# Base count of the gather and scatter completion semaphores between TensorE, ScalarE and VectorE in the routed-expert loop

A Trainium2 kernel in raw Bass, reviewed for correctness before it was run.

## The reference

~~~python
import jax, jax.numpy as jnp
from jax import lax
import numpy as np
D_MODEL = 1024
BATCH = 1
SEQ = 128
DEPTH = 2
DEC_BATCH = 1
DEC_SEQ = 256
PAST_LEN = 128
GRID_W = 64
N_MIX = (DEPTH + 1) // 2
N_CONV = DEPTH // 2
MLA_HEADS = 8
MLA_NOPE = 64
MLA_ROPE = 32
MLA_V = 64
Q_LORA = 384
KV_LORA = 256
ROPE_BASE = 10000.0
Q_BLOCK = 128
RET_HEADS = 8
RET_DK = 64
RET_DV = 64
RET_CHUNK = 128
EVEN_SPLITS = (Q_LORA, KV_LORA, MLA_ROPE, RET_HEADS * RET_DK, RET_HEADS * RET_DK,
               RET_HEADS * RET_DV, RET_HEADS * RET_DV)
IN_EVEN = sum(EVEN_SPLITS)
MIX_WIDTH = MLA_HEADS * MLA_V + RET_HEADS * RET_DV
CONV_W = 3
D_FF = 2816
N_EXPERTS = 8
TOP_K = 2
D_FF_EXPERT = 2816
ALPHA = (2.0 * DEPTH) ** 0.25
BETA = (8.0 * DEPTH) ** -0.25
kernel_name = 'hybrid_mla_retention_shortconv_diffusion_step'
def _layer_norm(x, g, b, eps=1e-5):
    xf = x.astype(jnp.float32)
    mu = jnp.mean(xf, -1, keepdims=True)
    var = jnp.mean(jnp.square(xf - mu), -1, keepdims=True)
    y = (xf - mu) * lax.rsqrt(var + eps)
    return (y * g.astype(jnp.float32) + b.astype(jnp.float32)).astype(x.dtype)
def _rms_norm(x, g, eps=1e-6):
    xf = x.astype(jnp.float32)
    y = xf * lax.rsqrt(jnp.mean(jnp.square(xf), -1, keepdims=True) + eps)
    return (y * g.astype(jnp.float32)).astype(x.dtype)
def _head_norm(x, eps=1e-5):
    xf = x.astype(jnp.float32)
    mu = jnp.mean(xf, -1, keepdims=True)
    var = jnp.mean(jnp.square(xf - mu), -1, keepdims=True)
    return (xf - mu) * lax.rsqrt(var + eps)
def _rope(x, cos, sin):
    xf = x.astype(jnp.float32)
    x1, x2 = xf[..., 0::2], xf[..., 1::2]
    out = jnp.stack([x1 * cos - x2 * sin, x1 * sin + x2 * cos], axis=-1)
    return out.reshape(x.shape).astype(x.dtype)
def _axial_angles(n_tok):
    rows = n_tok // GRID_W
    r, col = jnp.meshgrid(jnp.arange(rows, dtype=jnp.float32), jnp.arange(GRID_W, dtype=jnp.float32),
                          indexing='ij')
    r = r.reshape(-1)
    col = col.reshape(-1)
    n_freq = MLA_ROPE // 4
    freqs = 1.0 / (ROPE_BASE ** (jnp.arange(n_freq, dtype=jnp.float32) / n_freq))
    ang = jnp.concatenate([r[:, None] * freqs, col[:, None] * freqs], axis=-1)
    return jnp.cos(ang), jnp.sin(ang)
def _ret_angles(n_tok):
    theta = 1.0 / (10000.0 ** jnp.linspace(0.0, 1.0, RET_DK // 2, dtype=jnp.float32))
    ang = jnp.arange(n_tok, dtype=jnp.float32)[:, None] * theta
    return jnp.cos(ang), jnp.sin(ang)
def _split(x, sizes):
    idx = np.cumsum(np.array(sizes))[:-1].tolist()
    return jnp.split(x, idx, axis=-1)
def _modulation(cond, w_mod, b_mod):
    m = jax.nn.silu(cond) @ w_mod + b_mod
    return jnp.split(m[:, None, :], 6, axis=-1)
def _modulate(x, shift, scale):
    return x * (1.0 + scale) + shift
def _attention(q, k, v):
    B, Tq, H, dq = q.shape
    dv = v.shape[-1]
    nb = Tq // Q_BLOCK
    scale = dq ** -0.5
    qb = q.reshape(B, nb, Q_BLOCK, H, dq).transpose(1, 0, 2, 3, 4)
    def one_block(qblk):
        s = jnp.einsum('bqhd,bkhd->bhqk', qblk, k).astype(jnp.float32) * scale
        p = jax.nn.softmax(s, axis=-1).astype(v.dtype)
        return jnp.einsum('bhqk,bkhd->bqhd', p, v)
    out = lax.map(one_block, qb)
    return out.transpose(1, 0, 2, 3, 4).reshape(B, Tq, H, dv)
def _retention_scan(q, k, v, log_gamma, s0):
    B, T, H, _ = q.shape
    dv = v.shape[-1]
    C = RET_CHUNK
    n = T // C
    idx = jnp.arange(C, dtype=jnp.float32)
    diff = idx[:, None] - idx[None, :]
    decay_mat = jnp.where(diff >= 0, jnp.exp(jnp.maximum(diff, 0.0) * log_gamma[:, None, None]), 0.0)
    q_decay = jnp.exp((idx + 1.0) * log_gamma[:, None])
    k_decay = jnp.exp((C - 1.0 - idx) * log_gamma[:, None])
    c_decay = jnp.exp(C * log_gamma)
    def to_chunks(a):
        return a.astype(jnp.float32).reshape(B, n, C, H, a.shape[-1]).transpose(1, 0, 3, 2, 4)
    def step(S, qkv):
        qc, kc, vc = qkv
        scores = jnp.einsum('bhid,bhjd->bhij', qc, kc) * decay_mat
        inner = jnp.einsum('bhij,bhjv->bhiv', scores, vc)
        cross = jnp.einsum('bhid,bhdv->bhiv', qc, S) * q_decay[None, :, :, None]
        S = S * c_decay[None, :, None, None] + jnp.einsum('bhjd,bhjv->bhdv', kc * k_decay[None, :, :, None], vc)
        return S, inner + cross
    S_fin, out = lax.scan(step, s0.astype(jnp.float32), (to_chunks(q), to_chunks(k), to_chunks(v)))
    out = out.transpose(1, 0, 3, 2, 4).reshape(B, T, H, dv)
    return out, S_fin
def _retention(rq, rk, rv, rg, lg_f, lg_b, s0_f, s0_b):
    B, T = rq.shape[:2]
    yf, sf = _retention_scan(rq, rk, rv, lg_f, s0_f)
    yb, sb = _retention_scan(jnp.flip(rq, 1), jnp.flip(rk, 1), jnp.flip(rv, 1), lg_b, s0_b)
    y = _head_norm(yf + jnp.flip(yb, 1)).reshape(B, T, RET_HEADS * RET_DV).astype(rv.dtype)
    return y * jax.nn.silu(rg), sf.astype(rv.dtype), sb.astype(rv.dtype)
def _even_project(h, w_in, q_a_gain, kv_a_gain, w_q_b):
    B, T, _ = h.shape
    q_a, kv_a, k_pe, rq, rk, rv, rg = _split(h @ w_in, EVEN_SPLITS)
    q = (_rms_norm(q_a, q_a_gain) @ w_q_b).reshape(B, T, MLA_HEADS, MLA_NOPE + MLA_ROPE)
    ckv = _rms_norm(kv_a, kv_a_gain)
    rq = rq.reshape(B, T, RET_HEADS, RET_DK)
    rk = rk.reshape(B, T, RET_HEADS, RET_DK) * (RET_DK ** -0.5)
    rv = rv.reshape(B, T, RET_HEADS, RET_DV)
    return q, ckv, k_pe, rq, rk, rv, rg
def _mla_kv(ckv, k_pe, w_kv_b):
    B, T, _ = ckv.shape
    kv = (ckv @ w_kv_b).reshape(B, T, MLA_HEADS, MLA_NOPE + MLA_V)
    k_nope, v = kv[..., :MLA_NOPE], kv[..., MLA_NOPE:]
    k = jnp.concatenate([k_nope, jnp.broadcast_to(k_pe[:, :, None, :], (B, T, MLA_HEADS, MLA_ROPE))], axis=-1)
    return k, v
def _mix_context(h, w_in, q_a_gain, kv_a_gain, w_q_b, w_kv_b, lg_f, lg_b, w_out):
    B, L, _ = h.shape
    q, ckv, k_pe, rq, rk, rv, rg = _even_project(h, w_in, q_a_gain, kv_a_gain, w_q_b)
    k, v = _mla_kv(ckv, k_pe, w_kv_b)
    attn = _attention(q, k, v)
    zeros = jnp.zeros((B, RET_HEADS, RET_DK, RET_DV), jnp.float32)
    ret, sf, sb = _retention(rq, rk, rv, rg, lg_f, lg_b, zeros, zeros)
    y = jnp.concatenate([attn.reshape(B, L, MLA_HEADS * MLA_V), ret], axis=-1) @ w_out
    return y, ckv, k_pe, sf, sb
def _mix_latent(h, ckv_c, kpe_c, sf0, sb0, rope_cs, ret_cs, w_in, q_a_gain, kv_a_gain, w_q_b, w_kv_b,
                lg_f, lg_b, w_out):
    B, T, _ = h.shape
    q, ckv, k_pe, rq, rk, rv, rg = _even_project(h, w_in, q_a_gain, kv_a_gain, w_q_b)
    cos, sin = rope_cs
    q = jnp.concatenate([q[..., :MLA_NOPE], _rope(q[..., MLA_NOPE:], cos[:, None, :], sin[:, None, :])], axis=-1)
    k_pe = _rope(k_pe, cos, sin)
    k_l, v_l = _mla_kv(ckv, k_pe, w_kv_b)
    k_c, v_c = _mla_kv(ckv_c, kpe_c, w_kv_b)
    attn = _attention(q, jnp.concatenate([k_c, k_l], axis=1), jnp.concatenate([v_c, v_l], axis=1))
    rcos, rsin = ret_cs
    rq = _rope(rq, rcos[:, None, :], rsin[:, None, :])
    rk = _rope(rk, rcos[:, None, :], rsin[:, None, :])
    ret, _, _ = _retention(rq, rk, rv, rg, lg_f, lg_b, sf0, sb0)
    return jnp.concatenate([attn.reshape(B, T, MLA_HEADS * MLA_V), ret], axis=-1) @ w_out
def _short_conv(h, w_in, conv_w, w_out):
    b_gate, c_gate, u = jnp.split(h @ w_in, 3, axis=-1)
    z = c_gate * u
    zp = jnp.pad(z, ((0, 0), (1, 1), (0, 0)))
    y = zp[:, :-2] * conv_w[0] + zp[:, 1:-1] * conv_w[1] + zp[:, 2:] * conv_w[2]
    return (b_gate * y) @ w_out
def _swiglu(h, w_gate, w_up, w_down):
    return (jax.nn.silu(h @ w_gate) * (h @ w_up)) @ w_down
def _moe(h, router_w, router_b, exp_gate, exp_up, exp_down):
    logits = (h @ router_w).astype(jnp.float32) + router_b.astype(jnp.float32)
    top_val, top_idx = lax.top_k(logits, TOP_K)
    wts = jax.nn.softmax(top_val, axis=-1)
    combine = jnp.sum(jax.nn.one_hot(top_idx, N_EXPERTS, dtype=jnp.float32) * wts[..., None], axis=-2)
    combine = combine.astype(h.dtype)
    y = jnp.zeros_like(h)
    for e in range(N_EXPERTS):
        y = y + combine[..., e:e + 1] * _swiglu(h, exp_gate[e], exp_up[e], exp_down[e])
    return y
def setup_inputs(seed: int = 0) -> dict:
    key = jax.random.key(seed)
    ks = jax.random.split(key, 32)
    f32 = jnp.float32
    D = D_MODEL
    def nrm(i, shape, scale):
        return jax.random.normal(ks[i], shape, f32) * scale
    heads = np.arange(RET_HEADS, dtype=np.float32)
    decay_logit = jnp.asarray(np.log(2.0 ** (5.0 + heads) - 1.0), dtype=f32)
    return {
        'x_prompt': nrm(0, (BATCH, SEQ, D), 1.0),
        'x_sample': nrm(1, (DEC_BATCH, DEC_SEQ, D), 1.0),
        'c': nrm(2, (DEC_BATCH, D), 1.0),
        'cache_ckv': nrm(3, (DEC_BATCH, N_MIX, PAST_LEN, KV_LORA), 1.0),
        'cache_kpe': nrm(4, (DEC_BATCH, N_MIX, PAST_LEN, MLA_ROPE), 1.0),
        'state_ret_fwd': nrm(5, (DEC_BATCH, N_MIX, RET_HEADS, RET_DK, RET_DV), 0.5),
        'state_ret_bwd': nrm(6, (DEC_BATCH, N_MIX, RET_HEADS, RET_DK, RET_DV), 0.5),
        'c_ctx': nrm(7, (D,), 1.0),
        'w_mod': nrm(8, (DEPTH, D, 6 * D), D ** -0.5),
        'b_mod': nrm(9, (DEPTH, 6 * D), 0.02),
        'ln_g': 1.0 + nrm(10, (DEPTH, 2, D), 0.02),
        'ln_b': nrm(11, (DEPTH, 2, D), 0.02),
        'w_in_mix': nrm(12, (N_MIX, D, IN_EVEN), D ** -0.5),
        'q_a_gain': 1.0 + nrm(13, (N_MIX, Q_LORA), 0.02),
        'kv_a_gain': 1.0 + nrm(14, (N_MIX, KV_LORA), 0.02),
        'w_q_b': nrm(15, (N_MIX, Q_LORA, MLA_HEADS * (MLA_NOPE + MLA_ROPE)), Q_LORA ** -0.5),
        'w_kv_b': nrm(16, (N_MIX, KV_LORA, MLA_HEADS * (MLA_NOPE + MLA_V)), KV_LORA ** -0.5),
        'ret_decay_fwd': decay_logit[None, :] + nrm(17, (N_MIX, RET_HEADS), 0.1),
        'ret_decay_bwd': decay_logit[None, :] + nrm(18, (N_MIX, RET_HEADS), 0.1),
        'w_out_mix': nrm(19, (N_MIX, MIX_WIDTH, D), BETA * MIX_WIDTH ** -0.5),
        'w_in_conv': nrm(20, (N_CONV, D, 3 * D), D ** -0.5),
        'conv_w': nrm(21, (N_CONV, CONV_W, D), CONV_W ** -0.5),
        'w_out_conv': nrm(22, (N_CONV, D, D), BETA * D ** -0.5),
        'ffn_gate': nrm(23, (N_MIX, D, D_FF), D ** -0.5),
        'ffn_up': nrm(24, (N_MIX, D, D_FF), D ** -0.5),
        'ffn_down': nrm(25, (N_MIX, D_FF, D), BETA * D_FF ** -0.5),
        'router_w': nrm(26, (N_CONV, D, N_EXPERTS), D ** -0.5),
        'router_b': nrm(27, (N_CONV, N_EXPERTS), 0.01),
        'exp_gate': nrm(28, (N_CONV, N_EXPERTS, D, D_FF_EXPERT), D ** -0.5),
        'exp_up': nrm(29, (N_CONV, N_EXPERTS, D, D_FF_EXPERT), D ** -0.5),
        'exp_down': nrm(30, (N_CONV, N_EXPERTS, D_FF_EXPERT, D), BETA * D_FF_EXPERT ** -0.5),
    }
def reference(x_prompt, x_sample, c, cache_ckv, cache_kpe, state_ret_fwd, state_ret_bwd,
              c_ctx, w_mod, b_mod, ln_g, ln_b,
              w_in_mix, q_a_gain, kv_a_gain, w_q_b, w_kv_b, ret_decay_fwd, ret_decay_bwd, w_out_mix,
              w_in_conv, conv_w, w_out_conv,
              ffn_gate, ffn_up, ffn_down,
              router_w, router_b, exp_gate, exp_up, exp_down):
    n_lat = x_sample.shape[1]
    rope_cs = _axial_angles(n_lat)
    ret_cs = _ret_angles(n_lat)
    xp, xs = x_prompt, x_sample
    ckv_new, kpe_new, sf_new, sb_new = [], [], [], []
    for layer in range(DEPTH):
        j = layer // 2
        mp = _modulation(c_ctx[None], w_mod[layer], b_mod[layer])
        ms = _modulation(c, w_mod[layer], b_mod[layer])
        hp = _modulate(xp, mp[0], mp[1])
        hs = _modulate(xs, ms[0], ms[1])
        if layer % 2 == 0:
            lg_f = jax.nn.log_sigmoid(ret_decay_fwd[j].astype(jnp.float32))
            lg_b = jax.nn.log_sigmoid(ret_decay_bwd[j].astype(jnp.float32))
            yp, ckv, kpe, sf, sb = _mix_context(hp, w_in_mix[j], q_a_gain[j], kv_a_gain[j], w_q_b[j],
                                                w_kv_b[j], lg_f, lg_b, w_out_mix[j])
            ys = _mix_latent(hs, cache_ckv[:, j], cache_kpe[:, j], state_ret_fwd[:, j], state_ret_bwd[:, j],
                             rope_cs, ret_cs, w_in_mix[j], q_a_gain[j], kv_a_gain[j], w_q_b[j], w_kv_b[j],
                             lg_f, lg_b, w_out_mix[j])
            ckv_new.append(ckv)
            kpe_new.append(kpe)
            sf_new.append(sf)
            sb_new.append(sb)
        else:
            yp = _short_conv(hp, w_in_conv[j], conv_w[j], w_out_conv[j])
            ys = _short_conv(hs, w_in_conv[j], conv_w[j], w_out_conv[j])
        xp = _layer_norm(ALPHA * xp + mp[2] * yp, ln_g[layer, 0], ln_b[layer, 0])
        xs = _layer_norm(ALPHA * xs + ms[2] * ys, ln_g[layer, 0], ln_b[layer, 0])
        hp = _modulate(xp, mp[3], mp[4])
        hs = _modulate(xs, ms[3], ms[4])
        if layer % 2 == 0:
            fp = _swiglu(hp, ffn_gate[j], ffn_up[j], ffn_down[j])
            fs = _swiglu(hs, ffn_gate[j], ffn_up[j], ffn_down[j])
        else:
            fp = _moe(hp, router_w[j], router_b[j], exp_gate[j], exp_up[j], exp_down[j])
            fs = _moe(hs, router_w[j], router_b[j], exp_gate[j], exp_up[j], exp_down[j])
        xp = _layer_norm(ALPHA * xp + mp[5] * fp, ln_g[layer, 1], ln_b[layer, 1])
        xs = _layer_norm(ALPHA * xs + ms[5] * fs, ln_g[layer, 1], ln_b[layer, 1])
    new_ckv = jnp.stack(ckv_new, axis=1)
    new_kpe = jnp.stack(kpe_new, axis=1)
    new_ret_fwd = jnp.stack(sf_new, axis=1)
    new_ret_bwd = jnp.stack(sb_new, axis=1)
    return (xp, xs, new_ckv, new_kpe, new_ret_fwd, new_ret_bwd)
_drawn_inputs = setup_inputs
def setup_inputs(seed=0):
    import zlib
    import numpy as np
    out = dict(_drawn_inputs(seed))
    spreads = {}
    factors = {'cache_ckv': 4.302,
     'cache_kpe': 6.37,
     'state_ret_fwd': 3.557,
     'state_ret_bwd': 3.571,
     'q_a_gain': 8.0,
     'kv_a_gain': 2.914,
     'router_b': 6.16}
    for name, (base, spread) in spreads.items():
        noise = np.random.default_rng([zlib.crc32(name.encode()), seed]).standard_normal(out[name].shape)
        drawn = base * np.exp(spread * noise) if base else spread * noise
        out[name] = __import__('jax').numpy.asarray(drawn.astype(out[name].dtype))
    for name, factor in factors.items():
        out[name] = (out[name] * factor).astype(out[name].dtype)
    return out
~~~

## The kernel before

This version passed the check below.

Parts that the change does not touch are left out, as marked.

~~~python
from contextlib import ExitStack
import numpy as np
import concourse.bass as bass
from concourse import mybir
from concourse.bass import ds
F32 = mybir.dt.float32
F32R = mybir.dt.float32r
I32 = mybir.dt.int32
ALU = mybir.AluOpType
ACT = mybir.ActivationFunctionType
AX = mybir.AxisListType.X
P = 128
D = 1024
KD = D // P
TILES = 3
T_ALL = TILES * P
PAST = 128
Q_LORA, KV_LORA, ROPE, NOPE, HEADS, DV = 384, 256, 32, 64, 8, 64
HD = HEADS * DV
KQ, KKV = Q_LORA // P, KV_LORA // P
IN_EVEN = Q_LORA + KV_LORA + ROPE + 4 * HD
FF = 2816
N_EXP = 8
GRID_W = 64
ALPHA = (2.0 * 2) ** 0.25
ATT_SCALE = float(NOPE + ROPE) ** -0.5
RET_SCALE = float(DV) ** -0.5
LN_EPS, RMS_EPS = 1e-5, 1e-6
C_Q, C_KV, C_PE = 0, Q_LORA, Q_LORA + KV_LORA
C_RQ = C_PE + ROPE
C_RK, C_RV, C_RG = C_RQ + HD, C_RQ + 2 * HD, C_RQ + 3 * HD
PROJ_CHUNKS = [(0, 512), (512, C_RQ - 512), (C_RQ, 512), (C_RK, 512), (C_RV, 512), (C_RG, 512)]
UNIT = 2048
RAW = 3
SPLIT = 3
AHEAD = 2
PAIR = 256
PAIRS = FF // PAIR
PHASE_PAIRS = [range(0, 6), range(6, PAIRS)]
PHASE_DOWN = [[2, 2, 2, 2, 2, 1, 1], [2, 2, 2, 1, 1, 1, 1]]
FFN_UNITS = 2 * PAIRS + 14
U_MODA0 = 0
U_PROJ = U_MODA0 + 12
U_KV = U_PROJ + 11
U_QA, U_QB = U_KV + 1, U_KV + 2
# ... lines 46 to 49 left out
U_CONV = U_MODA1 + 12
U_OUT1 = U_CONV + 12
U_MODB1 = U_OUT1 + 4
U_MOE = U_MODB1 + 12
assert FFN_UNITS % RAW == 0 and FFN_UNITS % SPLIT == 0
R_COND, R_QG, R_CONVW, R_BMOD = 0, 16, 19, 43
# ... lines 56 to 94 left out
CONST, CONST_AT, MASKS, RET_TABLES, RANKS = _constants()
# ... lines 96 to 170 left out
MOD_CHUNKS = [(layer, v, h) for layer in (0, 1) for v in range(6) for h in (0, 1)]
MOD_POSTS = [0]
for _layer, _v, _h in MOD_CHUNKS:
    MOD_POSTS.append(MOD_POSTS[-1] + (2 if _v % 3 == 2 else 1))
def build(nc, t, outs):
    ctx = ExitStack()
    with ctx:
        sems = {}
        def sem(name):
            if name not in sems:
                sems[name] = ctx.enter_context(nc.semaphore(name))
            return sems[name]
        KB = 1024
# ... lines 184 to 186 left out
        ctx.enter_context(nc.sbuf_tensor("arena", [P, (arena_bytes - 64) // 4], F32))
# ... lines 188 to 201 left out
        X = own("X", [P, TILES, D])
        R_H, R_G, R_P, R_Y = region(24 * KB), region(24 * KB), region(36 * KB), region(12 * KB)
        R_S = region(9 * KB)
# ... lines 205 to 263 left out
        Y = place("Y", [P, TILES, D], F32, R_Y)
# ... lines 265 to 267 left out
        E = place("E", [P, 2, 3 * P], F32, R_Y, 6 * KB)
        ET = place("ET", [P, 2, 3 * P], F32, R_Y, 9 * KB)
# ... lines 270 to 287 left out
        ps = ctx.enter_context(nc.psum_tensor("ps", [P, 8, 512], F32))
# ... lines 289 to 432 left out
        def _(pe):
# ... lines 434 to 749 left out
                            if half == 0 and waiting is not None:
                                turn_prod(waiting)
                        waiting = c
                    if not single:
                        pe.wait_ge(sem("prod_ready"), val(pairs0 + waiting + 1, per, e))
                    last_pair = waiting
                    def ready(k):
                        if k % 2 == 0:
                            pe.wait_ge(sem("pT_lo"), val(pairs0 + pairs[0] + k // 2 + 1, per, e))
                    for d_ in down(prodT, PHASE_DOWN[phase], unit + u, acc, tiles, phase == 0 or not single,
                                   phase == 1 or not single, ready, e):
                        if d_ == 0:
                            turn_prod(last_pair)
                    u += len(PHASE_DOWN[phase])
                    if after_phase:
                        after_phase(phase)
            def dense_phase(phase):
                if phase == 0:
                    pe.wait_ge(sem("dense_in"), 1)
            pe.wait_ge(sem("hT_ready"), 2 * KD)
            ffn(hT, U_FFN0, TILES, None, after_phase=dense_phase)
            for g in range(12, 18):
                modulation(g, U_MODA1 + 2 * (g - 12))
            turn_x(2 * KD, TILES + 1)
            pe.wait_ge(sem("hT_ready"), 3 * KD)
            m = 0
            for f in range(4):
                for third in range(3):
                    w = Weights(pe, U_CONV + 3 * f + third)
                    for j in (0, 1):
                        if f:
                            pe.wait_ge(sem(("conv_c_in", "z_ready", "by_ready")[third]), 2 * (f - 1) + j + 1)
                        for k in range(KD):
                            cols = slice(k * 256 + j * P, k * 256 + (j + 1) * P)
                            last = product3(ps[:, m % 6, 0:T_ALL], (w.hi[:, cols], w.lo[:, cols]),
                                            [x[:, k, :] for x in hT], k == 0, k == KD - 1)
                        m += 1
                        if j == 0:
                            last.then_inc(sem("conv_out"), 1)
                    w.used(last)
            def ready_conv(k):
                if k == 0:
                    pe.wait_ge(sem("by_lo"), KD)
            for _ in down(byT, [2] * 4, U_OUT1, all_banks, TILES, True, True, ready_conv):
                pass
            for g in range(18, 24):
                modulation(g, U_MODB1 + 2 * (g - 18))
            turn_x(3 * KD, 2 * TILES + 1)
            pe.wait_ge(sem("hf_ready"), 4 * KD)
            pe.wait_ge(sem("rtr_in"), 32)
            for i in range(TILES):
                for k in range(KD):
                    last = mm(ps[:, 2, i * N_EXP:(i + 1) * N_EXP], hfT[:, k, i * P:(i + 1) * P], rtr_w[:, k, :],
                              start=k == 0, stop=k == KD - 1)
            last.then_inc(sem("logits_out"), 1)
            n = 0
            for i in range(TILES):
                for q in (0, 1):
                    if n >= 2:
                        pe.wait_ge(sem("Ht_lo"), n - 1)
                    for k in range(4):
                        last = nc.tensor.transpose(ps[:, 4 + n % 2, k * P:(k + 1) * P],
                                                   hfT[:, 4 * q + k, i * P:(i + 1) * P], ident)
                    last.then_inc(sem("Ht_turned"), 1)
                    n += 1
            pe.wait_ge(sem("chosen"), 1)
            pe.wait_ge(sem("ranks_in"), 16)
            for i in range(TILES):
                for j in range(i + 1):
                    mm(ps[:, 3, i * N_EXP:(i + 1) * N_EXP], rank_tab[:, 0 if j == i else 1, :],
                       rt[:, 0, j, :], start=j == 0, stop=j == i)
            for j in range(TILES):
                last = mm(ps[:, 3, 3 * N_EXP:4 * N_EXP], rank_tab[:, 1, :], rt[:, 0, j, :], start=j == 0, stop=j == TILES - 1)
            last.then_inc(sem("ranks_out"), 1)
            pe.wait_ge(sem("counts_ready"), 2)
            pe.wait_ge(sem("post_done"), MOD_POSTS[24])
            pe.wait_ge(sem("Ht_hi"), 2 * TILES)
            pe.wait_ge(sem("Ht_lo"), 2 * TILES)
            with pe.Fori(0, N_EXP) as e:
                count = pe.value_load(counts[0:1, 0, ds(e, 1)], min_val=0, max_val=T_ALL)
                tiles0 = pe.value_load(counts[0:1, 1, ds(e, 1)], min_val=0, max_val=3 * N_EXP)
                scat0 = pe.value_load(counts[0:1, 2, ds(e, 1)], min_val=0, max_val=6 * N_EXP)
                def expert(tiles):
                    pe.wait_ge(sem("y_added"), scat0 * 6 + 6)
                    for s in range(tiles):
                        g = tiles0 + s
                        if s:
                            pe.wait_ge(sem("g_lo"), g * 2)
                            pe.wait_ge(sem("g_hi"), g * 2)
                        pe.wait_ge(sem("sel_ready"), g + 1)
                        for i in range(TILES):
                            last = nc.tensor.transpose(ps[:, 6, i * P:(i + 1) * P], sel[:, i, :].bitcast(F32), ident)
                        last.then_inc(sem("selT_out"), 1)
                        for q in (0, 1):
                            if q == 1:
                                pe.wait_ge(sem("selT_ready"), g + 1)
                            for x in (0, 1):
                                for k in range(4):
                                    kc = 4 * q + k
                                    for i in range(TILES):
                                        last = mm(ps[:, 4 + 2 * q + x, k * P:(k + 1) * P],
                                                  H_tok[x][:, i, kc * P:(kc + 1) * P], sel[:, i, :],
                                                  start=i == 0, stop=i == TILES - 1)
                            last.then_inc(sem("g_out"), 1)
                    pe.wait_ge(sem("g_lo"), tiles0 * 2 + 2 * tiles)
                    pe.wait_ge(sem("g_hi"), tiles0 * 2 + 2 * tiles)
                    def scatter(phase):
                        if tiles == 1 and phase == 0:
                            return
                        for s in range(tiles):
                            k = 0 if tiles == 1 else phase * tiles + s
                            q = scat0 + k
                            pe.wait_ge(sem("yst_lo"), q + 1)
                            for m in range(6):
                                i, half = m // 2, m % 2
                                pe.wait_ge(sem("y_added"), q * 6 + (m + 5))
                                b = (6 if tiles == 3 else 4) + m % 2
                                cols = slice(half * 512, half * 512 + 512)
                                mm(ps[:, b, :], selT[:, s, i * P:(i + 1) * P], y_st[0][:, cols], start=True, stop=False)
                                mm(ps[:, b, :], selT[:, s, i * P:(i + 1) * P], y_st[1][:, cols], start=False,
                                   stop=True).then_inc(sem("y_out"), 1)
                    ffn(gT, U_MOE, tiles, e, after_phase=scatter)
                with pe.If(count > P):
                    with pe.If(count > 2 * P):
                        expert(3)
                    with pe.Else():
                        expert(2)
                    pe.nop()
                with pe.Else():
                    expert(1)
                pe.nop()
        @block.scalar
        def _(act):
            split = splitter(lambda n: act_split(act, n))
            step = [0]
            def chain(ins):
                step[0] += 1
                ins.then_inc(sem("act_step"), 1)
                act.wait_ge(sem("act_step"), step[0])
            def modulation(g, unit):
                split(unit)
                split(unit + 1)
                act.wait_ge(sem("w_used"), unit + 2)
                nc.scalar.copy(m4[:, :], ps[:, 6, :]).then_inc(sem("m4_ready"), 1)
            def modulate(first, shift, scale, dst=None):
                for k in range(KD):
                    act.wait_ge(sem("xT_ready"), first + k + 1)
                    if dst is None:
                        if k >= 2:
                            act.wait_ge(sem("hT_ready"), first + k - 1)
                        out = hf[:, k % 2, :]
                    else:
                        out = dst[:, k, :]
                    for cond, cols in ((0, slice(0, P)), (1, slice(P, T_ALL))):
                        last = nc.scalar.activation(out[:, cols], ps[:, 4 + k % 2, cols], ACT.Identity,
                                                    bias=mod_col[:, shift, k, cond:cond + 1],
                                                    scale=mod_col[:, scale, k, cond:cond + 1])
# ... lines 907 to 1024 left out
                pairs0 = 0 if e is None else PAIRS
                per = None if e is None else PAIRS
                def hidden_hi(c):
                    act.wait_ge(sem("pT_turned"), val(pairs0 + c + 1, per, e))
                    k = 2 * (c - PHASE_PAIRS[0 if c < 6 else 1][0])
                    for i in range(tiles):
                        b = (7 if i == 2 else 6) if tiles == 3 else 6 + c % 2
                        o = (i % 2) * PAIR
                        last = nc.scalar.copy(prodT[0][:, k:k + 2, i * P:(i + 1) * P],
                                              ps[:, b, o:o + PAIR].rearrange("p (j n) -> p j n", j=2))
                    last.then_inc(sem("pT_hi"), 1)
                u = 0
                for phase in (0, 1):
                    waiting = None
                    for c in PHASE_PAIRS[phase]:
                        for half in (0, 1):
                            splits(u)
                            u += 1
                            if half == 0 and waiting is not None:
                                hidden_hi(waiting)
                        waiting = c
                        act.wait_ge(sem("w_used"), val(unit + u, FFN_UNITS, e))
                        for i in range(tiles):
                            b = (c + phase) % 2 * tiles + i
                            last = nc.scalar.activation(prod[:, i, :], ps[:, b, 0:PAIR], ACT.Silu)
                        last.then_inc(sem("sg_ready"), 1)
                    for d_ in range(len(PHASE_DOWN[phase])):
                        splits(u)
                        u += 1
                        if d_ == 0:
                            hidden_hi(waiting)
                    if after_phase:
                        after_phase(phase, u)
            ffn(U_FFN0, TILES, None, lambda u: split(U_FFN0 + u))
            for g in range(12, 18):
                modulation(g, U_MODA1 + 2 * (g - 12))
            act.wait_ge(sem("post_done"), MOD_POSTS[18])
            modulate(2 * KD, 0, 1)
            for f in range(4):
                for third in range(3):
                    unit = U_CONV + 3 * f + third
                    split(unit)
                    for j in (0, 1):
                        m = 6 * f + 2 * third + j
                        if j == 0:
                            act.wait_ge(sem("conv_out"), 3 * f + third + 1)
                        else:
                            act.wait_ge(sem("w_used"), unit + 1)
                        if third == 0:
                            if f:
                                act.wait_ge(sem("z_ready"), 2 * (f - 1) + j + 1)
                            nc.scalar.copy(conv_c[:, j, :], ps[:, m % 6, 0:T_ALL]).then_inc(sem("conv_c_in"), 1)
                        if third == 2:
                            act.wait_ge(sem("by_ready"), 2 * f + j + 1)
                            nc.scalar.copy(byT[0][:, 2 * f + j, :], conv_y[:, j, :]).then_inc(sem("by_hi"), 1)
            for u in range(4):
                split(U_OUT1 + u)
            for g in range(18, 24):
                modulation(g, U_MODB1 + 2 * (g - 18))
            act.wait_ge(sem("post_done"), MOD_POSTS[24])
            modulate(3 * KD, 2, 3, dst=hfT)
            for n in range(2 * TILES):
                i, q = n // 2, n % 2
                act.wait_ge(sem("Ht_turned"), n + 1)
                nc.scalar.copy(H_tok[0][:, i, q * 512:(q + 1) * 512], ps[:, 4 + n % 2, :]).then_inc(sem("Ht_hi"), 1)
            act.wait_ge(sem("chosen_max"), 1)
            nc.scalar.activation(small[:, 8:8 + TILES], small[:, 0:TILES], ACT.Exp).then_inc(sem("gate_exp"), 1)
            act.wait_ge(sem("counts_ready"), 2)
            with act.Fori(0, N_EXP) as e:
                count = act.value_load(counts[0:1, 0, ds(e, 1)], min_val=0, max_val=T_ALL)
                tiles0 = act.value_load(counts[0:1, 1, ds(e, 1)], min_val=0, max_val=3 * N_EXP)
                scat0 = act.value_load(counts[0:1, 2, ds(e, 1)], min_val=0, max_val=6 * N_EXP)
                def expert(tiles):
                    for s in range(tiles):
                        g = tiles0 + s
                        act.wait_ge(sem("selT_out"), g + 1)
                        nc.scalar.copy(selT[:, s, :], ps[:, 6, 0:T_ALL]).then_inc(sem("selT_ready"), 1)
                        for q in (0, 1):
                            act.wait_ge(sem("g_out"), g * 2 + (q + 1))
                            nc.scalar.copy(gT[0][:, 4 * q:4 * q + 4, s * P:(s + 1) * P],
                                           ps[:, 4 + 2 * q, :].rearrange("p (k n) -> p k n", k=4)).then_inc(sem("g_hi"), 1)
                    def stage(phase, u):
                        if tiles == 1 and phase == 0:
                            return
                        act.wait_ge(sem("w_used"), val(U_MOE + u, FFN_UNITS, e))
                        for s in range(tiles):
                            k = 0 if tiles == 1 else phase * tiles + s
                            act.wait_ge(sem("y_out"), (scat0 + k) * 6)
                            b = 2 if tiles == 1 else 2 * s
                            nc.scalar.copy(y_st[0][:, :].rearrange("p (a n) -> p a n", a=2), ps[:, b:b + 2, :]).then_inc(sem("yst_hi"), 1)
                    ffn(U_MOE, tiles, e, lambda u: split_in_loop(act, act_split, u, e), after_phase=stage)
                with act.If(count > P):
                    with act.If(count > 2 * P):
                        expert(3)
                    with act.Else():
                        expert(2)
                    act.nop()
                with act.Else():
                    expert(1)
                with act.If(e < N_EXP - 1):
                    for v in range(AHEAD):
                        act_split(act, U_MOE + FFN_UNITS + v, e)
                act.nop()
        @block.vector
        def _(dve):
            split = splitter(lambda n: dve_split(dve, n))
            step = [0]
            tt, ts = nc.vector.tensor_tensor, nc.vector.tensor_scalar
            stt = nc.vector.scalar_tensor_tensor
            def chain(ins):
                step[0] += 1
                ins.then_inc(sem("dve_step"), 1)
                dve.wait_ge(sem("dve_step"), step[0])
            def modulation(g, unit):
                split(unit)
                split(unit + 1)
                layer, v, half = MOD_CHUNKS[g]
                bcol = (cols0[:, R_BMOD:R_BMOD + 48] if layer == 0 else cols1[:, :])
                if v % 3 == 2:
                    if half == 0:
                        dve.wait_ge(sem("gbias_in"), 16 * (g // 6 + 1))
                        if g > 6:
                            dve.wait_ge(sem("dve_step"), step[0])
                    for cond in (0, 1):
                        dve.wait_ge(sem("post_ready"), MOD_POSTS[g] + cond + 1)
                        cols = slice(half * 512, half * 512 + 512)
                        tt(gate_bc[:, cond, cols], ps[:, 7, :], gate_bias[:, cols], ALU.add).then_inc(sem("post_done"), 1)
                else:
                    dve.wait_ge(sem("post_ready"), MOD_POSTS[g] + 1)
                    b = bcol[:, v * KD + 4 * half:v * KD + 4 * half + 4].unsqueeze(2).broadcast_to([P, 4, 2])
                    src = ps[:, 7, 0:8].rearrange("p (k c) -> p k c", c=2)
                    slot = 2 * (v // 3) + v % 3
                    stt(mod_col[:, slot, 4 * half:4 * half + 4, :], src, float(v % 3), b, ALU.add, ALU.add).then_inc(sem("post_done"), 1)
            def split_h(first):
                for k in range(KD):
                    dve.wait_ge(sem("hf_ready"), first + k + 1)
                    nc.vector.tensor_copy(hT[0][:, k, :], hf[:, k % 2, :]).then_inc(sem("hT_hi"), 1)
                    dve.wait_ge(sem("hT_hi"), first + k + 1)
                    tt(hT[1][:, k, :], hf[:, k % 2, :], hT[0][:, k, :].bitcast(F32), ALU.subtract).then_inc(sem("hT_ready"), 1)
            def layer_norm(k, ready, src):
                for i in range(TILES):
                    ready(i)
                    cond = min(i, 1)
                    g = gate_bc[:, cond, :]
                    s = src(i)
                    y, g = (Y[:, i, :].rearrange("p (a n) -> p a n", a=2), g.rearrange("p (a n) -> p a n", a=2)) \
                        if len(s.shape) == 3 else (Y[:, i, :], g)
                    chain(tt(y, s, g, ALU.mult))
                    chain(stt(X[:, i, :], X[:, i, :], ALPHA, Y[:, i, :], ALU.mult, ALU.add))
                    for a in (0, 1):
                        chain(nc.vector.bn_stats(stats[:, i, a, :], X[:, i, a * 512:(a + 1) * 512]))
                    chain(nc.vector.bn_aggr(mv[:, i, 0:2], stats[:, i, :, :].rearrange("p a n -> p (a n)")))
                    ts(mv[:, i, 2:3], mv[:, i, 1:2], LN_EPS, None, ALU.add).then_inc(sem("ln_var"), 1)
                dve.wait_ge(sem("ln_rows_in"), 32 * (k + 1))
                for i in range(TILES):
                    dve.wait_ge(sem("ln_pow"), TILES * k + i + 1)
                    chain(ts(X[:, i, :], X[:, i, :], mv[:, i, 0:1], mv[:, i, 3:4], ALU.subtract, ALU.mult))
                    chain(tt(X[:, i, :], X[:, i, :], ln_rows[:, 0, :], ALU.mult))
                    tt(X[:, i, :], X[:, i, :], ln_rows[:, 1, :], ALU.add).then_inc(sem("x_ready"), 1)
            dve.wait_ge(sem("cond_hi"), 1)
            chain(tt(cond_lo[:, :], cond_f[:, :], cond_hi[:, :].bitcast(F32), ALU.subtract))
            for g, (src, o) in enumerate(((cond_hi, 0), (cond_lo, 0), (cond_hi, 8), (cond_lo, 8))):
                nc.vector.tensor_copy(st_cond[:, :, 32 * g:32 * g + 32],
                                      src[:, o:o + 8].bitcast(F32).unsqueeze(2).broadcast_to([P, KD, 32])).then_inc(sem("cond_ready"), 1)
            dve.wait_ge(sem("dec_in"), 32)
            chain(ts(small[:, 32:48], lg[:, :], -1.0, None, ALU.mult))
# ... lines 1191 to 1405 left out
                            if f:
                                dve.wait_ge(sem("by_hi"), 2 * (f - 1) + j + 1)
                            for z0, t0, nt in spans:
                                y = conv_y[:, j, t0:t0 + nt]
                                chain(ts(y, zz[:, j, z0:z0 + nt], cw(0, k), None, ALU.mult))
                                chain(stt(y, zz[:, j, z0 + 1:z0 + 1 + nt], cw(1, k), y, ALU.mult, ALU.add))
                                chain(stt(y, zz[:, j, z0 + 2:z0 + 2 + nt], cw(2, k), y, ALU.mult, ALU.add))
                        elif third == 2:
                            if j == 0:
                                dve.wait_ge(sem("conv_out"), 3 * f + third + 1)
                            else:
                                dve.wait_ge(sem("w_used"), unit + 1)
                            tt(conv_y[:, j, :], bank[:, 0:T_ALL], conv_y[:, j, :], ALU.mult).then_inc(sem("by_ready"), 1)
                            dve.wait_ge(sem("by_hi"), k + 1)
                            tt(byT[1][:, k, :], conv_y[:, j, :], byT[0][:, k, :].bitcast(F32), ALU.subtract).then_inc(sem("by_lo"), 1)
            for u in range(4):
                split(U_OUT1 + u)
            layer_norm(2, lambda i: dve.wait_ge(sem("w_used"), U_MODB1), acc)
            for g in range(18, 24):
                modulation(g, U_MODB1 + 2 * (g - 18))
            for n in range(2 * TILES):
                i, q = n // 2, n % 2
                dve.wait_ge(sem("Ht_hi"), n + 1)
                tt(H_tok[1][:, i, q * 512:(q + 1) * 512], ps[:, 4 + n % 2, :],
                   H_tok[0][:, i, q * 512:(q + 1) * 512].bitcast(F32), ALU.subtract).then_inc(sem("Ht_lo"), 1)
            dve.wait_ge(sem("logits_out"), 1)
            R = lambda j: rt[:, j, :, :]
            per_tile = lambda ap: ap.unsqueeze(2).broadcast_to([P, TILES, N_EXP])
            b8 = lambda ap: ap.unsqueeze(1).broadcast_to([P, TILES, N_EXP])
            dve.wait_ge(sem("rtr_in"), 32)
            chain(tt(R(1), ps[:, 2, 0:24].rearrange("p (i n) -> p i n", i=TILES), b8(rt_bias[:, :]), ALU.add))
            m1, m2, ix = small[:, 32:35], small[:, 36:39], small[:, 40:43]
            def best(logits, top, eq, one):
                chain(nc.vector.tensor_reduce(top, logits, AX, ALU.max))
                chain(tt(eq, logits, per_tile(top), ALU.is_equal))
                chain(tt(eq, eq, b8(cst("rank8")), ALU.mult))
                chain(nc.vector.tensor_reduce(ix, eq, AX, ALU.max))
                chain(tt(one, eq, per_tile(ix), ALU.is_equal))
            best(R(1), m1, R(2), R(3))
            chain(stt(R(4), R(3), -1e30, R(1), ALU.mult, ALU.add))
            best(R(4), m2, R(2), R(5))
            tt(R(0), R(3), R(5), ALU.add).then_inc(sem("chosen"), 1)
            dve.wait_ge(sem("chosen"), 1)
            tt(small[:, 0:TILES], m2, m1, ALU.subtract).then_inc(sem("chosen_max"), 1)
            dve.wait_ge(sem("gate_exp"), 1)
            ex, w1 = small[:, 8:11], small[:, 16:19]
            chain(ts(w1, ex, 1.0, None, ALU.add))
            chain(nc.vector.reciprocal(w1, w1))
            chain(tt(ex, ex, w1, ALU.mult))
            chain(tt(R(3), R(3), per_tile(w1), ALU.mult))
            chain(tt(R(5), R(5), per_tile(ex), ALU.mult))
            chain(tt(comb[:, :, :], R(3), R(5), ALU.add))
            dve.wait_ge(sem("ranks_out"), 1)
            chain(stt(posm[:, :, :], ps[:, 3, 0:24].rearrange("p (i n) -> p i n", i=TILES), 1.0, R(0), ALU.add, ALU.mult))
            chain(ts(posm[:, :, :], posm[:, :, :], -1.0, None, ALU.add))
            cnt, big, huge, run = (rt[:, 6 + j, 0, :] for j in range(4))
            chain(nc.vector.tensor_copy(cnt, ps[:, 3, 24:32]))
            chain(ts(big, cnt, float(P), None, ALU.is_gt))
            chain(ts(huge, cnt, float(2 * P), None, ALU.is_gt))
            chain(nc.vector.tensor_copy(counts[:, 0, :], cnt))
            for row, (w_big, w_huge) in ((1, (1.0, 1.0)), (2, (3.0, 2.0))):
                chain(ts(run, huge, w_huge, 1.0, ALU.mult, ALU.add))
                chain(stt(run, big, w_big, run, ALU.mult, ALU.add))
                before = rt[:, 10 + row - 1, 0, :]
                chain(nc.vector.memset(before, 0.0))
                for e_ in range(1, N_EXP):
                    chain(tt(before[:, e_:e_ + 1], before[:, e_ - 1:e_], run[:, e_ - 1:e_], ALU.add))
                nc.vector.tensor_copy(counts[:, row, :], before).then_inc(sem("counts_ready"), 1)
            dve.wait_ge(sem("counts_ready"), 2)
            for m in range(6):
                nc.vector.memset(Y[:, m // 2, (m % 2) * 512:(m % 2) * 512 + 512], 0.0).then_inc(sem("y_added"), 1)
            with dve.Fori(0, N_EXP) as e:
                count = dve.value_load(counts[0:1, 0, ds(e, 1)], min_val=0, max_val=T_ALL)
                tiles0 = dve.value_load(counts[0:1, 1, ds(e, 1)], min_val=0, max_val=3 * N_EXP)
                scat0 = dve.value_load(counts[0:1, 2, ds(e, 1)], min_val=0, max_val=6 * N_EXP)
                def expert(tiles):
                    for s in range(tiles):
                        g = tiles0 + s
                        dve.wait_ge(sem("g_out"), g * 2)
                        for i in range(TILES):
                            last = ts(sel[:, i, :], cst("iota"), float(s * P), posm[:, i, ds(e, 1)], ALU.add, ALU.is_equal)
                        last.then_inc(sem("sel_ready"), 1)
                        for q in (0, 1):
                            dve.wait_ge(sem("g_out"), g * 2 + (q + 1))
                            nc.vector.tensor_copy(gT[1][:, 4 * q:4 * q + 4, s * P:(s + 1) * P],
                                                  ps[:, 5 + 2 * q, :].rearrange("p (k n) -> p k n", k=4)).then_inc(sem("g_lo"), 1)
                    def gather_back(phase, u):
                        if tiles == 1 and phase == 0:
                            return
                        for s in range(tiles):
                            k = 0 if tiles == 1 else phase * tiles + s
                            q = scat0 + k
                            b = 2 if tiles == 1 else 2 * s
                            dve.wait_ge(sem("yst_hi"), q + 1)
                            tt(y_st[1][:, :].rearrange("p (a n) -> p a n", a=2), ps[:, b:b + 2, :],
                               y_st[0][:, :].rearrange("p (a n) -> p a n", a=2).bitcast(F32), ALU.subtract).then_inc(sem("yst_lo"), 1)
                            for m in range(6):
                                i, half = m // 2, m % 2
                                bk = (6 if tiles == 3 else 4) + m % 2
                                y = Y[:, i, half * 512:half * 512 + 512]
                                dve.wait_ge(sem("y_added"), q * 6 + (m + 1))
                                dve.wait_ge(sem("y_out"), q * 6 + (m + 1))
                                stt(y, ps[:, bk, :], comb[:, i, ds(e, 1)], y, ALU.mult, ALU.add).then_inc(sem("y_added"), 1)
                    ffn(U_MOE, tiles, e, lambda u: split_in_loop(dve, dve_split, u, e), gather_back)
                with dve.If(count > P):
                    with dve.If(count > 2 * P):
                        expert(3)
                    with dve.Else():
                        expert(2)
                    dve.nop()
                with dve.Else():
                    expert(1)
                with dve.If(e < N_EXP - 1):
                    for v in range(AHEAD):
                        dve_split(dve, U_MOE + FFN_UNITS + v, e)
                dve.nop()
            dve.drain().then_inc(sem("moe_done"), 1)
            dve.wait_ge(sem("moe_done"), 1)
            layer_norm(3, lambda i: None, lambda i: Y[:, i, :])
_OUTS = [((1, 128, 1024), "float32"), ((1, 256, 1024), "float32"), ((1, 1, 128, 256), "float32"),
         ((1, 1, 128, 32), "float32"), ((1, 1, 8, 64, 64), "float32"), ((1, 1, 8, 64, 64), "float32")]
def kernel(**inputs):
    import concourse.bacc as bacc
    from concourse.bass_utils import run_bass_kernel_spmd
    nc = bacc.Bacc("TRN2", target_bir_lowering=False, num_devices=1)
    arrays = {k: np.ascontiguousarray(v) for k, v in inputs.items()}
    q = arrays["w_q_b"].reshape(1, Q_LORA, HEADS, NOPE + ROPE)
    arrays["w_q_b"] = np.concatenate([q[..., :NOPE].reshape(1, Q_LORA, -1), q[..., NOPE:].reshape(1, Q_LORA, -1)], -1)
    kv = arrays["w_kv_b"].reshape(1, KV_LORA, HEADS, NOPE + DV)
    arrays["w_kv_b"] = np.concatenate([kv[..., :NOPE].reshape(1, KV_LORA, -1), kv[..., NOPE:].reshape(1, KV_LORA, -1)], -1)
    arrays |= {"const": CONST, "masks": MASKS, "ret_tables": RET_TABLES, "ranks": RANKS}
    feed, t = {}, {}
    for name, a in arrays.items():
        feed[f"in_{name}"] = a
        t[name] = nc.dram_tensor(f"in_{name}", a.shape, mybir.dt.from_np(a.dtype), kind="ExternalInput").ap()
    outs = [nc.dram_tensor(f"out_{i}", s, mybir.dt.from_np(np.dtype(d)), kind="ExternalOutput").ap()
            for i, (s, d) in enumerate(_OUTS)]
    build(nc, t, outs)
    r = run_bass_kernel_spmd(nc, [feed], core_ids=[0])
    return tuple(r.results[0][f"out_{i}"] for i in range(len(_OUTS)))
~~~

## The change

The expert loop tells ScalarE and VectorE that gathered tokens (`g_out`) and scattered outputs (`y_out`) lie in PSUM, using thresholds computed from `tiles0` and `scat0`. The change gives each of these semaphores one credit from TensorE just before the loop and raises every consumer threshold by one. The first trip therefore waits on a real event, TensorE's arrival at the loop, instead of on the value zero. The rest of the protocol, its banks and its buffers stay as they were.

~~~diff
--- before.py
+++ after.py
@@ -824,8 +824,10 @@
             pe.wait_ge(sem("counts_ready"), 2)
             pe.wait_ge(sem("post_done"), MOD_POSTS[24])
             pe.wait_ge(sem("Ht_hi"), 2 * TILES)
             pe.wait_ge(sem("Ht_lo"), 2 * TILES)
+            pe.sem_inc(sem("g_out"), 1)
+            pe.sem_inc(sem("y_out"), 1)
             with pe.Fori(0, N_EXP) as e:
                 count = pe.value_load(counts[0:1, 0, ds(e, 1)], min_val=0, max_val=T_ALL)
                 tiles0 = pe.value_load(counts[0:1, 1, ds(e, 1)], min_val=0, max_val=3 * N_EXP)
                 scat0 = pe.value_load(counts[0:1, 2, ds(e, 1)], min_val=0, max_val=6 * N_EXP)
@@ -1099,18 +1101,18 @@
                         g = tiles0 + s
                         act.wait_ge(sem("selT_out"), g + 1)
                         nc.scalar.copy(selT[:, s, :], ps[:, 6, 0:T_ALL]).then_inc(sem("selT_ready"), 1)
                         for q in (0, 1):
-                            act.wait_ge(sem("g_out"), g * 2 + (q + 1))
+                            act.wait_ge(sem("g_out"), g * 2 + (q + 2))
                             nc.scalar.copy(gT[0][:, 4 * q:4 * q + 4, s * P:(s + 1) * P],
                                            ps[:, 4 + 2 * q, :].rearrange("p (k n) -> p k n", k=4)).then_inc(sem("g_hi"), 1)
                     def stage(phase, u):
                         if tiles == 1 and phase == 0:
                             return
                         act.wait_ge(sem("w_used"), val(U_MOE + u, FFN_UNITS, e))
                         for s in range(tiles):
                             k = 0 if tiles == 1 else phase * tiles + s
-                            act.wait_ge(sem("y_out"), (scat0 + k) * 6)
+                            act.wait_ge(sem("y_out"), (scat0 + k) * 6 + 1)
                             b = 2 if tiles == 1 else 2 * s
                             nc.scalar.copy(y_st[0][:, :].rearrange("p (a n) -> p a n", a=2), ps[:, b:b + 2, :]).then_inc(sem("yst_hi"), 1)
                     ffn(U_MOE, tiles, e, lambda u: split_in_loop(act, act_split, u, e), after_phase=stage)
                 with act.If(count > P):
@@ -1480,14 +1482,14 @@
                 scat0 = dve.value_load(counts[0:1, 2, ds(e, 1)], min_val=0, max_val=6 * N_EXP)
                 def expert(tiles):
                     for s in range(tiles):
                         g = tiles0 + s
-                        dve.wait_ge(sem("g_out"), g * 2)
+                        dve.wait_ge(sem("g_out"), g * 2 + 1)
                         for i in range(TILES):
                             last = ts(sel[:, i, :], cst("iota"), float(s * P), posm[:, i, ds(e, 1)], ALU.add, ALU.is_equal)
                         last.then_inc(sem("sel_ready"), 1)
                         for q in (0, 1):
-                            dve.wait_ge(sem("g_out"), g * 2 + (q + 1))
+                            dve.wait_ge(sem("g_out"), g * 2 + (q + 2))
                             nc.vector.tensor_copy(gT[1][:, 4 * q:4 * q + 4, s * P:(s + 1) * P],
                                                   ps[:, 5 + 2 * q, :].rearrange("p (k n) -> p k n", k=4)).then_inc(sem("g_lo"), 1)
                     def gather_back(phase, u):
                         if tiles == 1 and phase == 0:
@@ -1503,9 +1505,9 @@
                                 i, half = m // 2, m % 2
                                 bk = (6 if tiles == 3 else 4) + m % 2
                                 y = Y[:, i, half * 512:half * 512 + 512]
                                 dve.wait_ge(sem("y_added"), q * 6 + (m + 1))
-                                dve.wait_ge(sem("y_out"), q * 6 + (m + 1))
+                                dve.wait_ge(sem("y_out"), q * 6 + (m + 2))
                                 stt(y, ps[:, bk, :], comb[:, i, ds(e, 1)], y, ALU.mult, ALU.add).then_inc(sem("y_added"), 1)
                     ffn(U_MOE, tiles, e, lambda u: split_in_loop(dve, dve_split, u, e), gather_back)
                 with dve.If(count > P):
                     with dve.If(count > 2 * P):
~~~

## The check

The check is the build for the chip, then a run in the instruction-level simulator with its race detector on. The run must end, and the outputs must be finite and agree with the reference within bounds. The ways it can end:

A. it passes
B. a data race: two accesses to the same memory (SBUF, PSUM or DRAM) that nothing orders, a PSUM bank conflict among them
C. a semaphore race: a wait that different increments can meet, or an increment or clear that is not ordered with a wait and can change what the wait sees
D. deadlock or hang: instructions wait on each other for ever, whether the build finds the cycle, the simulator stops, or the run times out
E. NaN or inf turns up in an output or on the way
F. wrong values: finite, but they differ from the reference by more than the check allows
G. a read of memory that was never written or still holds another tile's data, or an access out of bounds
H. the build refuses the kernel: no space, an operand or instruction that the hardware rules do not allow, or a check of the builder such as low-precision accumulation
I. the chip stops the program with an error

## The review, before the run

The change touches only `g_out` and `y_out`. The main risk is a wait that missed its offset. The next is the nature of the new increment.

**Producers.** `pe.sem_inc(sem("g_out"), 1)` and `pe.sem_inc(sem("y_out"), 1)` stand before `pe.Fori`, so each runs once, not once per expert. In the loop, `g_out` gains one per `q`, two per token tile. `y_out` gains one per `m`, six per scatter. `tiles0` sums `1 + big + huge`, which is 1, 2 or 3 per expert. `scat0` sums `1 + 3*big + 2*huge`, which is 1, 4 or 6. That matches one scatter for a single tile and `2 * tiles` otherwise.

**g_out waits.**
- Before tile g the count is 1 + 2g. VectorE waits for `g * 2 + 1` before rewriting `sel`, so all earlier gathers are complete.
- After half q the count is 1 + 2g + q + 1. ScalarE and VectorE both wait for `g * 2 + (q + 2)`, which is exact.
- For g = 0 the values are 1, 2, 3. For expert 1 after a three-tile expert (g = 3) they are 7, 8, 9, against 1 + 6 = 7 already counted.

**y_out waits.**
- Before scatter q the count is 1 + 6q. ScalarE waits for `(scat0 + k) * 6 + 1` before overwriting `y_st[0]`, so the previous scatter's matmuls have read it.
- After block m the count is 1 + 6q + m + 1. VectorE waits for `q * 6 + (m + 2)`.
- With q = 4, m = 5 that is 31, the sixth increment of the fifth scatter.

**Missed sites.** The `expert` bodies of TensorE, ScalarE and VectorE are shown whole. TensorE waits on neither semaphore; it uses `sel_ready`, `selT_ready`, `g_lo`, `g_hi`, `yst_lo` and `y_added`. All five consumer waits carry the offset. The visible parts of `ffn` wait on `w_used`, `pT_*`, `prod_ready` and `val(...)`. An old wait in an omitted line would pass one block early, but nothing shown suggests one.

**Kind of increment.** The Trainium skill's "PSUM — Partial Sum Buffer" warns that a sequencer-only increment does not show that earlier matmuls completed. Here it need not. The only waits that the credit alone meets are VectorE's first `sel` wait and ScalarE's first `y_st` wait, and both were waits on zero before. Every wait that guards a PSUM read still needs an increment attached to a matmul. The credit precedes all those matmuls in TensorE's program, so they cannot overtake it. Moreover, the first gather waits for `sel_ready`, which VectorE raises only after seeing the credit.

**Deadlock.** VectorE now blocks at g = 0 until TensorE passes `counts_ready`, `post_done`, `Ht_hi` and `Ht_lo`. VectorE's and ScalarE's contributions to these all come before their own loops. ScalarE's first `y_out >= 1` is met before the loop starts. No new cycle appears.

**PSUM banks.** Gathers use banks 4 to 7, guarded by `g_lo` and `g_hi`. Scatter banks are guarded by `y_added >= q * 6 + (m + 5)`, which counts the six initial memsets. Neither semaphore is changed. Bank 6 is still copied to `selT` before the q = 1 gather, through `selT_ready`.

**Both directions of reuse.** `y_added` and `g_lo`/`g_hi` keep their old bases, and no expression compares them with the primed counters.

**Numerics, shapes and initial data.** No operand, slice or dtype changes. The sums and their order are the same.

**Build.** The new thresholds are the same kind of register expression as before, with a different constant. `sem_inc` is not used elsewhere in the shown text, so its acceptance on this engine is a small open risk.

The least trust belongs to the pair of `pe.sem_inc` lines: a sequencer increment shares a semaphore with increments on matmul completion, and a strict detector might object. Program order appears to answer that.

Chances: A 86%, B 2%, C 4%, D 2%, E 0.5%, F 1.5%, G 0.5%, H 3%, I 0.5%.
Forecast: A.

## The result

The version passed the check.

## Which parts matter

Each of these was run through the same check:

- the change without its part at lines 828 to 828 (from `with pe.Fori(0, N_EXP) as e:`) of the kernel before: deadlocked ("DeadlockException: Deadlock detected! / simulate(): machine quiescent with 41 timeline(s) still parked — deadlock: /   core 0 I-1011: parked on SemWait { wait: SyncWait { sync_type: semaphore, id: 135, ant_name: Some("moe_done"), wait_mode: sem_ge_imm, wait_value: Some(1), wait_reg: None }, receive_overhead_ns: 8 }")
- the change without its part at lines 1103 to 1103 (from `act.wait_ge(sem("g_out"), g * 2 + (q + 1))`) of the kernel before: failed with a data race ("PsumBankConflict: PSUM bank conflict (core 0): Activation READ(ps) and the earlier PE WRITE(ps) both use PSUM bank 4, partitions 0-31, and nothing orders them: the earlier instruction is PE instruction #3651 and engine Activation is only synchronized with PE instructions through #3646. Two engines may not access one 2048-byte PSUM bank within the same 32-partition quadrant at the same time, reads included and whether or not their bytes overlap (here partitions 0-127 on PE and 0-127 on Activation): the bank is one single-ported RAM per partition and the h")
- the change without its part at lines 1112 to 1112 (from `act.wait_ge(sem("y_out"), (scat0 + k) * 6)`) of the kernel before: failed with a data race ("RaceCondition: Single-core race (core 0) / WRITE(y_hi_120) without proper synchronization with prior op READ(y_hi_120) which is PE instruction #4212, but this WRITE is only synchronized with PE instructions through #4211. / Prior Instruction I-7705 :  PE Matmult wait:S[y_added]>=R[PE_tmp_7702] out=[dt.float32@ps_set+2560:[[4096, 128], [1, 512]]] in=[dt.float32r@y_hi_120_set+512:[[1024, 128], [1, 512]], dt.float32r@selT_130_set+256:[[1152, 128], [1, 128]]] start_tensor_calc=True stop_tensor_calc=False tile_size=(128, 128) tile_position=(0, 0) ")

## Why

The change moves the base of two counters by one. It holds because both credits are issued once and all five consumer waits moved with them.

**The credit.** `pe.sem_inc(sem("g_out"), 1)` and `pe.sem_inc(sem("y_out"), 1)` stand before `pe.Fori`, so each counter starts the loop at 1 and later trips add none. The rest comes from matmuls: two `g_out` per token tile, six `y_out` per scatter.

The run without this part deadlocked. At g = 0 VectorE would wait for `g_out` at 1 before writing `sel` and raising `sel_ready`. TensorE waits for `sel_ready` at `g + 1`, that is 1, before the transposes and gather matmuls that raise `g_out`. Neither can go first. The printed entry, parked on `moe_done`, fits a later effect: that semaphore is raised only after VectorE's loop. The part holds both lines; removing one alone was not run.

**ScalarE's gather copy.** Before tile g the count is 1 + 2g, and half q raises it to 2g + q + 2. The wait `g * 2 + (q + 2)` is that number. The old `g * 2 + (q + 1)` is already met before half q completes. The run that kept it reported a conflict between an Activation read and a PE write on bank 4. Bank 4 is `4 + 2 * q` at q = 0, which fits ScalarE copying while the gather still writes.

**ScalarE's rewrite of `y_st[0]`.** Before scatter number q the count is 1 + 6q, and the wait is `(scat0 + k) * 6 + 1`. The old threshold is met when five of the preceding six blocks are done.

The run that kept it raced on a write of `y_hi_120` against one PE read. The printed matmul reads the second 512 columns of `y_hi_120` and `selT` at offset 256, so i = 2 and half = 1: block m = 5 at s = 0. It writes `ps` at 2560, which is bank 5, so the expert had one or two tiles. ScalarE was ordered through instruction #4211 and the matmul is #4212, exactly one block short.

**VectorE's waits.** The lower-half gather copy uses the same `g * 2 + (q + 2)`. The accumulation into `Y` uses `q * 6 + (m + 2)`, the count after block m. By the same arithmetic, the old values would let VectorE read a bank still being written. These were not run.

The wait `g * 2 + 1` before `sel` adds nothing after g = 0. VectorE has by then passed the previous tile's q = 1 wait, which is (g − 1) · 2 + 3 = 2g + 1. At g = 0 only the credit meets it. Keeping its old threshold would probably also pass (not run).

**Sequencer increment.** No wait takes the credit as proof that a matmul completed. The values it meets alone, `g_out` at 1 and `y_out` at 1, were waits on zero before. Every guard on a gather or scatter result still needs a matmul's increment.

**Not settled.** The runs do not show which of `expert(1)`, `expert(2)` and `expert(3)` were taken, beyond the bank 5 matmul. Omitted lines, including parts of `ffn`, are covered only by the full version's pass.

## On a chip

The pass leaves open the real timing of TensorE's sequencer increment next to increments raised on matmul completion. The code makes this harmless, because every guard on a gather or scatter result still needs a matmul's own increment. The Trainium skill's "PSUM — Partial Sum Buffer" says a sequencer instruction's increment does not show that earlier matmuls finished; no chip run is shown.

## The review in hindsight

The forecast of A was right. The deciding step was counting both semaphores from the base of 1 and matching all five thresholds: 1 + 2g and 2g + q + 2 for `g_out`, 1 + 6q and 6q + m + 2 for `y_out`. The left-out runs back two of those thresholds and the need for the credit. The review also asked the right question about the `sem_inc` lines, whether any wait takes the credit for a completed matmul, and closed it from the code.

One step is true but carries less than it seems to. The review says "VectorE waits for `g * 2 + 1` before rewriting `sel`, so all earlier gathers are complete". For g above 0 that is already guaranteed by VectorE's own q = 1 wait on the previous tile, which has the same value, 2g + 1. The line matters only at g = 0, where it waits for the credit. This does not alter the forecast.

The review's deadlock check covered the new wait at g = 0. It did not spell out that the credit is now indispensable, which the first left-out run shows.

## What to carry to other kernels

When a counter gets a credit before a loop, recount every wait on it from the new base, and check that the credit is issued once rather than on every trip. A threshold left one too low can pass one block early: here that gave a PSUM bank conflict in one run and an overwrite of an operand that nothing ordered after its read in another. Raised thresholds without the credit deadlocked. If the credit is a sequencer increment, make sure no wait takes it as proof that engine work is complete, unless the crediting engine has waited for that work or drained before the credit.
